# A change to a kernel

A Trainium2 kernel in Tile for eight cores. Each change is traced through the code before it is run; then its result is given, and at the end why.

## The inputs

From the reference program:

~~~python
D_MODEL = 2048
BATCH = 1
SEQ = 256
DEPTH = 1
GRID_W = 64
N_MEM = 256
HEAD_DIM = 128
NA_HEADS = 8
NA_WIN_ROWS = 8
NA_WIN_COLS = 16
SG_GROUPS = 4
SG_CHUNK = 128
MEM_HEADS = 4
D_NA = NA_HEADS * HEAD_DIM
D_SG = SG_GROUPS * HEAD_DIM
D_MEM = MEM_HEADS * HEAD_DIM
D_MIX = D_NA + D_SG + D_MEM
D_IN = 3 * D_NA + 2 * D_SG + D_MEM
D_FF = 5632
EPS = 1e-6
NEG_INF = -1e30
kernel_name = "hybrid_natten_gmlp_memxattn_macaron"
_drawn_inputs = setup_float32
def setup_float32(seed: int = 0) -> dict:
    key = jax.random.key(0)
    ks = jax.random.split(key, 32)
    L = DEPTH
    def nrm(k, shape, scale):
        return jax.random.normal(k, shape, jnp.float32) * scale
    def gain(k, shape):
        return 1.0 + 0.05 * jax.random.normal(k, shape, jnp.float32)
    return {
        "x": nrm(ks[0], (BATCH, SEQ, D_MODEL), 1.0),
        "mem": nrm(ks[1], (BATCH, N_MEM, D_MODEL), 1.0),
        "ffn1_norm_pre": gain(ks[2], (L, D_MODEL)),
        "ffn1_w_gate_up": nrm(ks[3], (L, D_MODEL, 2 * D_FF), D_MODEL ** -0.5),
        "ffn1_w_down": nrm(ks[4], (L, D_FF, D_MODEL), D_FF ** -0.5),
        "ffn1_norm_post": gain(ks[5], (L, D_MODEL)),
        "mix_norm_pre": gain(ks[6], (L, D_MODEL)),
        "mem_norm": gain(ks[7], (L, D_MODEL)),
        "w_in": nrm(ks[8], (L, D_MODEL, D_IN), D_MODEL ** -0.5),
        "w_mem_kv": nrm(ks[9], (L, D_MODEL, 2 * D_MEM), D_MODEL ** -0.5),
        "na_rpb": nrm(ks[10], (L, NA_HEADS, 2 * NA_WIN_ROWS - 1, 2 * NA_WIN_COLS - 1), 0.1),
        "sg_ln_gain": gain(ks[11], (L, SG_GROUPS, HEAD_DIM)),
        "sg_ln_bias": nrm(ks[12], (L, SG_GROUPS, HEAD_DIM), 0.02),
        "sg_w_spatial": nrm(ks[13], (L, SG_GROUPS, SG_CHUNK, SG_CHUNK), SG_CHUNK ** -0.5),
        "sg_b_spatial": nrm(ks[14], (L, SG_GROUPS, SG_CHUNK), 0.02),
        "out_norm_na": gain(ks[15], (L, D_NA)),
        "out_norm_sg": gain(ks[16], (L, D_SG)),
        "out_norm_mem": gain(ks[17], (L, D_MEM)),
        "w_out": nrm(ks[18], (L, D_MIX, D_MODEL), D_MIX ** -0.5),
        "mix_norm_post": gain(ks[19], (L, D_MODEL)),
        "ffn2_norm_pre": gain(ks[20], (L, D_MODEL)),
        "ffn2_w_gate_up": nrm(ks[21], (L, D_MODEL, 2 * D_FF), D_MODEL ** -0.5),
        "ffn2_w_down": nrm(ks[22], (L, D_FF, D_MODEL), D_FF ** -0.5),
        "ffn2_norm_post": gain(ks[23], (L, D_MODEL)),
        "final_norm": gain(ks[24], (L, D_MODEL)),
    }
def setup_float32(seed=0):
    import zlib
    import numpy as np
    out = dict(_drawn_inputs(seed))
    spreads = {}
    factors = {'sg_ln_gain': 3.228,
     'sg_ln_bias': 8.0,
     'sg_b_spatial': 8.0,
     'out_norm_sg': 3.215,
     'out_norm_mem': 3.365,
     'ffn2_norm_post': 3.634}
    for name, (base, spread) in spreads.items():
        noise = np.random.default_rng([zlib.crc32(name.encode()), seed]).standard_normal(out[name].shape)
        drawn = base * np.exp(spread * noise) if base else spread * noise
        out[name] = __import__('jax').numpy.asarray(drawn.astype(out[name].dtype))
    for name, factor in factors.items():
        out[name] = (out[name] * factor).astype(out[name].dtype)
    return out
def setup_inputs():
    return {k: jnp.asarray(v).astype(jnp.bfloat16) for k, v in setup_float32(0).items()}
~~~

## The kernel

This version passes the check below.

~~~python
from concourse import bass, mybir
BF = mybir.dt.bfloat16
F32 = mybir.dt.float32
A = mybir.AluOpType
AF = mybir.ActivationFunctionType
AX = mybir.AxisListType
ALL = [list(range(8))]
D = 2048
KT = 16
EPS = 1e-6
NEG = -1e30
SCALE = 128 ** -0.5
def input_shard_spec():
    return {}
class K:
    def __init__(self, tc, ins, out):
        self.tc, self.nc, self.ins, self.out = tc, tc.nc, ins, out
    def consts(self):
        nc, cp = self.nc, self.cp
        self.ident = cp.tile([128, 128], BF, name="ident")
        nc.gpsimd.memset(self.ident[:], 0.0)
        nc.gpsimd.affine_select(out=self.ident[:], in_=self.ident[:], compare_op=A.not_equal, fill=1.0,
                                base=0, pattern=[[-1, 128]], channel_multiplier=1)
        self.flip = cp.tile([128, 128], BF, name="flip")
        nc.gpsimd.memset(self.flip[:], 0.0)
        for s in (63, 191):
            nc.gpsimd.affine_select(out=self.flip[:], in_=self.flip[:], compare_op=A.not_equal, fill=1.0,
                                    base=-s, pattern=[[1, 128]], channel_multiplier=1)
        nc.gpsimd.memset(self.flip[0:64, 64:128], 0.0)
        nc.gpsimd.memset(self.flip[64:128, 0:64], 0.0)
        self.bd = cp.tile([128, 16, 8], F32, name="bd")
        nc.gpsimd.memset(self.bd[:], 1.0 / D)
        nc.gpsimd.affine_select(out=self.bd[:], in_=self.bd[:], compare_op=A.is_ge, fill=0.0,
                                base=0, pattern=[[-8, 16], [0, 8]], channel_multiplier=1)
        nc.gpsimd.affine_select(out=self.bd[:], in_=self.bd[:], compare_op=A.is_ge, fill=0.0,
                                base=7, pattern=[[8, 16], [0, 8]], channel_multiplier=-1)
        self.mhalf = cp.tile([128, 16], F32, name="mhalf")
        nc.gpsimd.memset(self.mhalf[:], -0.5)
        self.bd16 = cp.tile([128, 16], F32, name="bd16")
        nc.gpsimd.tensor_scalar(out=self.bd16[:], in0=self.bd[:, :, 0], scalar1=D / 8.0, scalar2=None, op0=A.mult)
        self.ones128 = cp.tile([128, 128], F32, name="ones128")
        nc.gpsimd.memset(self.ones128[:], 1.0)
        self.ones = cp.tile([128, 1], BF, name="ones")
        nc.gpsimd.memset(self.ones[:], 1.0)
    def load(self, us, out, in_):
        self.loads.append((us, out, in_))
    def pull(self, us, after=None):
        while self.loads and us > 0:
            t, o, i = self.loads.pop(0)
            us -= t
            d = self.nc.sync.dma_start(out=o, in_=i)
            if after is not None:
                self.tc.add_manual_dep(d.ins, after.ins.name, mybir.DependencyInfo(
                    mybir.DependencyClass.Sync, mybir.DependencyReason.DATA), reason="load behind exchange")
                after = None
    def load_x(self):
        nc, cp, q = self.nc, self.cp, self.nc.sync
        self.rows = cp.tile([16, 128], BF, name="rows")
        self.xin = [self.xp.tile([128, D], BF, name="xin") for _ in range(2)]
        q.dma_start(out=self.xin[0][:, 0:1024], in_=self.ins["x"][0, 0:128, 0:1024])
        q.dma_start(out=self.xin[0][:, 1024:2048], in_=self.ins["x"][0, 0:128, 1024:2048])
        q.dma_start(out=self.rows[0:16, :], in_=self.ins["ffn1_norm_pre"][0].rearrange("(k f) -> k f", f=128))
    def load_x1(self):
        self.nc.sync.dma_start(out=self.xin[1][:], in_=self.ins["x"][0, 128:256, :])
    def load_small1(self):
        nc, cp, ins, pid, grp = self.nc, self.cp, self.ins, self.pid, self.grp
        q = nc.sync
        self.rows2 = cp.tile([64, 128], BF, name="rows2")
        nc.gpsimd.memset(self.rows2[:], 0.0)
        q.dma_start(out=self.rows2[0:16, :], in_=ins["mem_norm"][0].rearrange("(k f) -> k f", f=128))
        q.dma_start(out=self.rows2[32:33, :], in_=ins["out_norm_na"][0:1, bass.ds(pid * 128, 128)])
        q.dma_start(out=self.rows2[33:34, :], in_=ins["out_norm_sg"][0:1, bass.ds(grp * 128, 128)])
        q.dma_start(out=self.rows2[34:35, :], in_=ins["out_norm_mem"][0:1, bass.ds(grp * 128, 128)])
        self.xres = []
        for hf in range(2):
            t = cp.tile([128, 256], BF, name=f"xres{hf}")
            q.dma_start(out=t[:], in_=ins["x"][0, bass.ds(pid * 16 + hf * 128, 16), :].rearrange("t (c f) -> t c f", f=256))
            self.xres.append(t)
        self.g = {}
        self.load_gain("ffn1_norm_post")
        self.load_gain("mix_norm_pre")
    def load_gain(self, n):
        t = self.cp.tile([128, 256], BF, name="g_" + n)
        a = self.ins[n][0, 0:1]
        self.nc.sync.dma_start(out=t[:], in_=bass.AP(a.tensor, 0, [[0, 16], [256, 8], [1, 256]]))
        self.g[n] = t
    def load_small2(self):
        nc, cp, ins, pid, grp = self.nc, self.cp, self.ins, self.pid, self.grp
        q = nc.sync
        self.lng = cp.tile([128, 128], BF, name="lng")
        self.lnb = cp.tile([128, 128], BF, name="lnb")
        self.bsb = cp.tile([128, 128], BF, name="bsb")
        self.wsr = cp.tile([128, 128], BF, name="wsr")
        for t, n in ((self.lng, "sg_ln_gain"), (self.lnb, "sg_ln_bias"), (self.bsb, "sg_b_spatial")):
            q.dma_start(out=t[:], in_=ins[n][0, bass.ds(grp, 1), :].broadcast_to([128, 128]))
        q.dma_start(out=self.wsr[:], in_=ins["sg_w_spatial"][0, bass.ds(grp, 1), :, :].rearrange("o p q -> (o p) q"))
        self.bmr = []
        a = ins["na_rpb"][0, bass.ds(pid, 1), 0:1, 0:1]
        for hf in range(2):
            t = cp.tile([128, 4, 64], BF, name=f"bmr{hf}")
            for rr in range(2):
                r = hf * 2 + rr
                src = bass.AP(a.tensor, a.offset + ((7 - r) * 31 - 48), [[1, 64], [31, 4], [1, 64]])
                q.dma_start(out=t[rr * 64:(rr + 1) * 64], in_=src)
            self.bmr.append(t)
        for n in ("mix_norm_post", "ffn2_norm_pre", "ffn2_norm_post", "final_norm"):
            self.load_gain(n)
    def col_gains(self, rows, name):
        nc = self.nc
        n = rows.shape[0]
        ps = self.ptp.tile([128, n], BF, name="tp")
        nc.tensor.transpose(ps[:], rows[:], self.ident[0:n, 0:n])
        t = self.cp.tile([128, n], F32, name=name)
        nc.vector.tensor_copy(t[:], ps[:])
        return t
    def prep_late(self):
        nc, cp = self.nc, self.cp
        ps = self.ptp.tile([128, 128], BF, name="tp")
        nc.tensor.transpose(ps[:], self.wsr[:], self.ident[:])
        self.wsT = cp.tile([128, 128], BF, name="wsT")
        nc.scalar.copy(self.wsT[:], ps[:])
        self.bm = []
        for hf in range(2):
            psb = self.ptp.tile([128, 256], F32, name="tp")
            nc.tensor.matmul(psb[:], self.flip[:], self.bmr[hf][:].rearrange("p a b -> p (a b)"), start=True, stop=True)
            t = cp.tile([128, 4, 64], F32, name=f"bm{hf}")
            nc.scalar.copy(t[:].rearrange("p a b -> p (a b)"), psb[:])
            for rr in range(2):
                v = t[rr * 64:(rr + 1) * 64]
                nc.gpsimd.affine_select(out=v[:, :, 16:64], in_=v[:, :, 16:64], compare_op=A.is_gt, fill=NEG,
                                        base=8 - 16, pattern=[[0, 4], [-1, 48]], channel_multiplier=1)
                nc.gpsimd.affine_select(out=v[:, :, 0:48], in_=v[:, :, 0:48], compare_op=A.is_ge, fill=NEG,
                                        base=8, pattern=[[0, 4], [1, 48]], channel_multiplier=-1)
            self.bm.append(t)
    def rsqrt(self, dst, src, n=1):
        self.nc.gpsimd.tensor_tensor(out=dst, in0=src, in1=self.mhalf[:, 0:n], op=A.pow)
    def transpose_x(self, hf, xT, gcol):
        nc = self.nc
        x = self.xin[hf]
        for k4 in range(4):
            ps = self.pacc.tile([128, 4, 128], BF, name="acc")
            for kk in range(4):
                k = k4 * 4 + kk
                nc.tensor.transpose(ps[:, kk, :], x[:, k * 128:(k + 1) * 128], self.ident[:])
            o = xT[:, k4 * 4:k4 * 4 + 4, hf * 128:(hf + 1) * 128]
            if k4 % 2 == 0:
                nc.vector.tensor_tensor(out=o, in0=ps[:], in1=gcol[:, k4 * 4:k4 * 4 + 4].unsqueeze(2).broadcast_to([128, 4, 128]), op=A.mult)
            else:
                for kk in range(4):
                    k = k4 * 4 + kk
                    nc.scalar.activation(o[:, kk, :], ps[:, kk, :], AF.Copy, scale=gcol[:, k:k + 1])
    def tok_r(self, x):
        nc = self.nc
        ss = self.sm.tile([128, 4], F32, name="nss")
        for i in range(2):
            j = self.bp.tile([128, 8, 128], BF, name="part", bufs=3)
            nc.scalar.activation(j[:].rearrange("p a b -> p (a b)"), x[:, i * 1024:(i + 1) * 1024], AF.Square, accum_out=ss[:, i:i + 1])
        nc.vector.tensor_tensor(out=ss[:, 2:3], in0=ss[:, 0:1], in1=ss[:, 1:2], op=A.add)
        nc.vector.tensor_scalar(out=ss[:, 1:2], in0=ss[:, 2:3], scalar1=1.0 / D, scalar2=EPS, op0=A.mult, op1=A.add)
        self.rsqrt(ss[:, 2:3], ss[:, 1:2])
        return ss[:, 2:3]
    def bcast_r(self, r, rbc):
        nc = self.nc
        dg = self.sm.tile([128, 128], F32, name="dg")
        nc.vector.tensor_scalar(out=dg[:], in0=self.ident[:], scalar1=r, scalar2=None, op0=A.mult)
        ps = self.ptp.tile([128, 128], F32, name="tp")
        nc.tensor.matmul(ps[:], self.ones128[:], dg[:], start=True, stop=True)
        nc.vector.tensor_copy(rbc, ps[:])
    def load_gu(self, wgu_d, first):
        nc, pid = self.nc, self.pid
        wgu = self.wp.tile([128, 16, 2, 704], BF, name="wgu")
        v = wgu_d[0].rearrange("(k p) (h f) -> p k h f", p=128, h=2)
        for k in range(16):
            if first and k == 4:
                self.load_x1()
            self.load(1.04, wgu[:, k], v[:, k, :, bass.ds(pid * 704, 704)])
        return wgu
    def load_wd(self, wd_d):
        nc, pid = self.nc, self.pid
        wd = self.wp.tile([128, 6, 2048], BF, name="wd")
        for j in range(5):
            self.load(1.59, wd[:, j, :], wd_d[0, bass.ds(pid * 704 + 64 + j * 128, 128), :])
        self.load(0.8, wd[64:128, 5, :], wd_d[0, bass.ds(pid * 704, 64), :])
        return wd
    def gu(self, wgu, xk, rbc, hT, hf):
        nc = self.nc
        bank = [self.pacc.tile([128, 4, 128], F32, name="acc") for _ in range(3)]
        place = [(0, 0), (0, 1), (0, 2), (0, 3), (2, 0), (2, 1), (1, 0), (1, 1), (1, 2), (1, 3), (2, 2)]
        first, last = {0: 0, 1: 6, 2: 4}, {0: 3, 1: 9, 2: 10}
        wf = wgu[:].rearrange("p k h f -> p k (h f)")
        def mm(k, n):
            b, q = place[n]
            nc.tensor.matmul(bank[b][:, q, :], wf[:, k, n * 128:(n + 1) * 128], xk(k),
                             start=(k == 0 and first[b] == n), stop=(k == 15 and last[b] == n))
        for k in range(12):
            for n in range(11):
                mm(k, n)
            yield
        for b in (0, 2, 1):
            for k in range(12, 16):
                for n in range(11):
                    if place[n][0] == b:
                        mm(k, n)
            if b:
                yield
        tok = slice(hf * 128, hf * 128 + 128)
        t = self.sm.tile([128, 6, 128], F32, name="gt")
        t2 = self.sm.tile([128, 5, 128], F32, name="gt2")
        s = self.sm.tile([128, 6, 128], F32, name="gs")
        def scale(o, i, n):
            nc.vector.tensor_tensor(out=o, in0=i, in1=rbc.unsqueeze(1).broadcast_to([128, n, 128]), op=A.mult)
        scale(t[:, 0:4, :], bank[0][:], 4)
        scale(t[:, 4:6, :], bank[2][:, 0:2, :], 2)
        nc.scalar.activation(s[0:64, 0:5, :], t[64:128, 0:5, :], AF.Silu)
        nc.scalar.activation(s[64:128, 0:5, :], t[0:64, 1:6, :], AF.Silu)
        nc.scalar.activation(s[64:128, 5, :], t[0:64, 0, :], AF.Silu)
        scale(t2[:, 0:4, :], bank[1][:], 4)
        scale(t2[:, 4:5, :], bank[2][:, 2:3, :], 1)
        nc.vector.tensor_tensor(out=hT[:, 0:5, tok], in0=s[:, 0:5, :], in1=t2[:], op=A.mult)
        nc.vector.tensor_tensor(out=hT[64:128, 5, tok], in0=s[64:128, 5, :], in1=t[64:128, 5, :], op=A.mult)
    def down(self, wd, hT, hf, sems):
        nc, cc = self.nc, self.cc
        wv = wd[:].rearrange("p j (c i f) -> p j i c f", c=8, i=2)
        recv = self.recv[hf]
        for i in range(2):
            part = self.bp.tile([128, 8, 128], BF, name="part", bufs=3)
            for q in range(2):
                ps = self.pacc.tile([128, 512], F32, name="acc")
                for j in range(6):
                    lo = 0 if j < 5 else 64
                    nc.tensor.matmul(ps[:], hT[lo:128, j, hf * 128:(hf + 1) * 128],
                                     wv[lo:128, j, i, q * 4:(q + 1) * 4, :], start=(j == 0), stop=(j == 5))
                    if j == 2:
                        yield
                o = part[:, q * 4:(q + 1) * 4, :].rearrange("p c f -> p (c f)")
                if q == 0:
                    nc.scalar.copy(o, ps[:])
                else:
                    nc.scalar.copy(o[:, 0:256], ps[:, 0:256])
                    self.ev = nc.vector.tensor_copy(o[:, 256:512], ps[:, 256:512])
                if q == 1:
                    inc = cc.remote_dma_broadcast_einops(recv[:, :, i, :], part[:], remote_sem=sems[i],
                                                         rearrange="R (S p) c f -> S (p c) R f")
                    cc.wait_inc(sems[i], inc, acquire=[recv[:, :, i, :]])
                yield
    def row_r(self, cols, w):
        nc = self.nc
        ps = self.ptp.tile([128, 1], F32, name="tp")
        for n, c in enumerate(cols):
            nc.tensor.matmul(ps[:], self.bd[:].rearrange("p a b -> p (a b)"), c, start=(n == 0), stop=(n == len(cols) - 1))
        t = self.sm.tile([128, 2], F32, name="rr", bufs=2)
        nc.vector.tensor_scalar(out=t[:, 0:1], in0=ps[:], scalar1=w ** -2, scalar2=EPS * w ** -2, op0=A.mult, op1=A.add)
        self.rsqrt(t[:, 1:2], t[:, 0:1])
        return t[:, 1:2]
    def pre_res(self, hres, gnext):
        t = self.cp.tile([128, 256], F32, name="hresg", bufs=2)
        self.nc.gpsimd.tensor_tensor(out=t[:], in0=hres[:], in1=gnext[:], op=A.mult)
        return t
    def chain(self, src, gpost, gnext, hres, hresg, w, sems, dst, rdst, keep, final):
        nc, cc = self.nc, self.cc
        ss = self.sm.tile([128, 4], F32, name="css", bufs=2)
        fg = self.sm.tile([128, 256], F32, name="fg", bufs=2)
        kind, f = src
        for i in range(2):
            sl = slice(i * 128, i * 128 + 128)
            if kind == "sum":
                ps = self.pacc.tile([128, 128], F32, name="acc")
                for r in range(8):
                    nc.tensor.matmul(ps[:], self.ident[:], f[:, r, i, :], start=(r == 0), stop=(r == 7))
                fi = ps[:]
            else:
                fi = f[:, sl]
            junk = self.sm.tile([128, 256], BF, name="junkc", bufs=2)
            nc.scalar.activation(junk[:, sl], fi, AF.Square, accum_out=ss[:, i:i + 1])
            nc.vector.tensor_tensor(out=fg[:, sl], in0=fi, in1=gpost[:, sl], op=A.mult)
        yield
        fgp = self.sm.tile([128, 256], F32, name="fgp", bufs=2)
        nc.vector.tensor_tensor(out=fgp[:], in0=fg[:], in1=gnext[:], op=A.mult)
        r = self.row_r([ss[:, 0:1], ss[:, 1:2]], w)
        h = self.cp.tile([128, 256], F32, name=keep, bufs=2)
        if final:
            hg = self.sm.tile([128, 256], F32, name="s", bufs=2)
        else:
            hg = self.sm.tile([128, 256], BF, name="hg", bufs=2)
        if not final:
            nc.vector.scalar_tensor_tensor(out=hg[:], in0=fgp[:], scalar=r, in1=hresg[:], op0=A.mult, op1=A.add)
        nc.vector.scalar_tensor_tensor(out=h[:], in0=fg[:], scalar=r, in1=hres[:], op0=A.mult, op1=A.add)
        if final:
            nc.vector.scalar_tensor_tensor(out=hg[:], in0=fgp[:], scalar=r, in1=hresg[:], op0=A.mult, op1=A.add)
        junk = self.sm.tile([128, 256], BF, name="junkc", bufs=2)
        yield
        if final:
            nc.scalar.activation(junk[:], h[:], AF.Square, accum_out=ss[:, 2:3])
            r2 = self.row_r([ss[:, 2:3]], 1.0)
            o = self.bp.tile([128, 256], BF, name="fin", bufs=2)
            nc.vector.tensor_scalar(out=o[:], in0=hg[:], scalar1=r2, scalar2=None, op0=A.mult)
            inc = cc.remote_dma_broadcast_einops(dst[:], o[:], remote_sem=sems[0], repeat="R p f -> S p R f")
            cc.wait_inc(sems[0], inc, acquire=[dst[:]])
            yield
            return
        snd = self.bp.tile([128, 16, 8, 2], BF, name="snd", bufs=2)
        for i in range(2):
            ps = self.ptp.tile([128, 16, 8], BF, name="tp")
            nc.tensor.transpose(ps[:].rearrange("p t c -> p (t c)"), hg[:, i * 128:(i + 1) * 128], self.ident[:])
            if i == 0:
                nc.scalar.copy(snd[:, :, :, i], ps[:])
            else:
                self.ev = nc.vector.tensor_copy(snd[:, :, :, i], ps[:])
        inc = cc.remote_dma_broadcast_einops(dst[:], snd[:].rearrange("p t c i -> p (t c i)"), remote_sem=sems[0],
                                             repeat="R p f -> S p R f")
        cc.wait_inc(sems[0], inc, acquire=[dst[:]])
        nc.scalar.activation(junk[:], h[:], AF.Square, accum_out=ss[:, 2:3])
        yield
        r2 = self.row_r([ss[:, 2:3]], 1.0)
        m16 = self.sm.tile([128, 16], F32, name="m16", bufs=2)
        nc.vector.tensor_scalar(out=m16[:], in0=self.bd16[:], scalar1=r2, scalar2=None, op0=A.mult)
        yield
        ps = self.ptp.tile([128, 16], F32, name="tp")
        nc.tensor.matmul(ps[:], self.ones128[:], m16[:], start=True, stop=True)
        r16 = self.bp.tile([128, 16], F32, name="r16", bufs=2)
        nc.vector.tensor_copy(r16[:], ps[:])
        inc = cc.remote_dma_broadcast_einops(rdst, r16[:], remote_sem=sems[1], repeat="R p f -> S p R f")
        cc.wait_inc(sems[1], inc, acquire=[rdst])
        self.hout = h
        yield
    def load_mixer(self, parts):
        nc, pid, grp = self.nc, self.pid, self.grp
        w = self.ins["w_in"][0].rearrange("(k p) f -> p k f", p=128)
        if 0 in parts:
            self.win = self.wp.tile([128, 6, 16, 128], BF, name="win")
        offs = (pid * 128, pid * 128 + 1024, pid * 128 + 2048, grp * 128 + 3072, grp * 128 + 3584, grp * 128 + 4096)
        for s in parts:
            for k in (0, 8):
                self.load(1.46, self.win[:, s, k:k + 8], w[:, k:k + 8, bass.ds(offs[s], 128)])
    def load_mem(self):
        nc, grp = self.nc, self.grp
        wk = self.ins["w_mem_kv"][0].rearrange("(k p) f -> p k f", p=128)
        self.memx = []
        for hf in range(2):
            t = self.xp.tile([128, D], BF, name="xin")
            self.load(1.57, t[:], self.ins["mem"][0, hf * 128:(hf + 1) * 128, :])
            self.memx.append(t)
    def load_wkv(self):
        nc, grp = self.nc, self.grp
        wk = self.ins["w_mem_kv"][0].rearrange("(k p) f -> p k f", p=128)
        self.wkv = self.wp.tile([128, 2, 16, 128], BF, name="wkv")
        for s, off in enumerate((grp * 128, grp * 128 + 512)):
            for k in (0, 8):
                self.load(1.46, self.wkv[:, s, k:k + 8], wk[:, k:k + 8, bass.ds(off, 128)])
    def load_wout(self):
        nc, pid = self.nc, self.pid
        w = self.ins["w_out"][0].rearrange("(k p) f -> p k f", p=128)
        self.wout = self.wp.tile([128, 16, 256], BF, name="wout")
        for k in range(0, 16, 8):
            self.load(1.57, self.wout[:, k:k + 8], w[:, k:k + 8, bass.ds(pid * 256, 256)])
    def mem_norm(self):
        for hf in range(2):
            r = self.tok_r(self.memx[hf])
            self.nc.vector.tensor_scalar(out=self.memx[hf][:], in0=self.memx[hf][:], scalar1=r, scalar2=None, op0=A.mult)
    def mem_T(self):
        nc = self.nc
        self.memT = self.bp.tile([128, 16, 256], BF, name="xT")
        for hf in range(2):
            x = self.memx[hf]
            for k4 in range(4):
                ps = self.ptp.tile([128, 4, 128], BF, name="tp")
                for kk in range(4):
                    k = k4 * 4 + kk
                    nc.tensor.transpose(ps[:, kk, :], x[:, k * 128:(k + 1) * 128], self.ident[:])
                o = self.memT[:, k4 * 4:k4 * 4 + 4, hf * 128:(hf + 1) * 128]
                nc.vector.tensor_tensor(out=o, in0=ps[:], in1=self.gcol2[:, k4 * 4:k4 * 4 + 4].unsqueeze(2).broadcast_to([128, 4, 128]), op=A.mult)
                yield
    def mem_kv(self):
        nc = self.nc
        memT = self.memT
        self.kmT = self.cp.tile([128, 256], BF, name="kmT")
        self.vm = self.cp.tile([128, 2, 128], BF, name="vm")
        ps = self.pacc.tile([128, 256], F32, name="acc")
        for k in range(16):
            nc.tensor.matmul(ps[:], self.wkv[:, 0, k, :], memT[:, k, :], start=(k == 0), stop=(k == 15))
            if k % 4 == 3:
                yield
        nc.scalar.copy(self.kmT[:], ps[:])
        ps = self.pacc.tile([128, 2, 128], F32, name="acc")
        for m in range(2):
            for k in range(16):
                nc.tensor.matmul(ps[:, m, :], memT[:, k, m * 128:(m + 1) * 128], self.wkv[:, 1, k, :],
                                 start=(k == 0), stop=(k == 15))
                if k % 8 == 7:
                    yield
        nc.scalar.copy(self.vm[:], ps[:])
    def proj_na(self, hf):
        nc = self.nc
        xk = self.xn1[:, hf].rearrange("p r (t k) -> p k (r t)", k=16)
        rb = self.rn1[:, hf].rearrange("p r t -> p (r t)")
        ps = self.pacc.tile([128, 2, 128], F32, name="acc")
        for s in range(2):
            for k in range(16):
                nc.tensor.matmul(ps[:, s, :], self.win[:, s, k, :], xk[:, k, :], start=(k == 0), stop=(k == 15))
                if k % 8 == 7:
                    yield
        nc.vector.tensor_tensor(out=self.qkv[:, 0:2, hf, :], in0=ps[:], in1=rb.unsqueeze(1).broadcast_to([128, 2, 128]), op=A.mult)
        ps = self.pacc.tile([128, 128], F32, name="acc")
        for k in range(16):
            nc.tensor.matmul(ps[:], xk[:, k, :], self.win[:, 2, k, :], start=(k == 0), stop=(k == 15))
            if k == 7:
                yield
        nc.scalar.copy(self.qkv[:, 2, hf, :], ps[:])
        yield
    def select_unit(self):
        nc = self.nc
        self.xsel = self.bp.tile([128, 16, 256], BF, name="xT")[:, 0:8].rearrange("p a b -> p (a b)")
        nc.vector.tensor_copy(self.xsel[:], self.xn1[:, bass.ds(self.half, 1)].rearrange("p o r f -> p (o r f)"))
        self.rsel = self.sm.tile([128, 128], F32, name="rsel")
        nc.vector.tensor_copy(self.rsel[:], self.rn1[:, bass.ds(self.half, 1)].rearrange("p o r t -> p (o r t)"))
        self.rcol = self.sm.tile([128, 1], F32, name="rcol")
        j = self.sm.tile([128, 128], F32, name="dg")
        nc.vector.tensor_tensor_reduce(out=j[:], in0=self.rsel[:], in1=self.ident[:], scale=1.0, scalar=0.0,
                                       op0=A.mult, op1=A.add, accum_out=self.rcol[:])
    def proj_unit(self):
        nc = self.nc
        xk = self.xsel.rearrange("p (r t k) -> p k (r t)", k=16, r=8)
        ps = self.pacc.tile([128, 128], F32, name="acc")
        for k in range(16):
            nc.tensor.matmul(ps[:], self.win[:, 5, k, :], xk[:, k, :], start=(k == 0), stop=(k == 15))
            if k == 7:
                yield
        self.qm = self.sm.tile([128, 128], BF, name="qm")
        nc.vector.tensor_tensor(out=self.qm[:], in0=ps[:], in1=self.rsel[:], op=A.mult)
        yield
        self.gs = self.sm.tile([128, 6, 128], F32, name="gs")
        self.uv = self.gs[:, 4:6].rearrange("p a b -> p (a b)")
        ps = self.pacc.tile([128, 128], F32, name="acc")
        for k in range(16):
            nc.tensor.matmul(ps[:], xk[:, k, :], self.win[:, 4, k, :], start=(k == 0), stop=(k == 15))
            if k == 7:
                yield
        nc.scalar.activation(self.uv[:, 128:256], ps[:], AF.Copy, scale=self.rcol[:])
        yield
        ps = self.pacc.tile([128, 128], F32, name="acc")
        for k in range(16):
            nc.tensor.matmul(ps[:], self.win[:, 3, k, :], xk[:, k, :], start=(k == 0), stop=(k == 15))
            if k == 7:
                yield
        nc.vector.tensor_tensor(out=self.uv[:, 0:128], in0=ps[:], in1=self.rsel[:], op=A.mult)
        yield
    def attn(self, slot):
        nc = self.nc
        ps = self.pacc.tile([128, 256], F32, name="acc")
        s = self.sm.tile([128, 256], F32, name="s", bufs=2)
        if slot < 2:
            nc.tensor.matmul(ps[:], self.qkv[:, 0, slot, :], self.qkv[:, 1].rearrange("p a b -> p (a b)"), start=True, stop=True)
            nc.vector.scalar_tensor_tensor(out=s[:], in0=ps[:], scalar=SCALE, in1=self.bm[slot][:].rearrange("p a b -> p (a b)"),
                                           op0=A.mult, op1=A.add)
            v, gcol, src = self.qkv[:, 2], 32, s
        else:
            nc.tensor.matmul(ps[:], self.qm[:], self.kmT[:], start=True, stop=True)
            v, gcol, src = self.vm[:], 34, ps
        st = self.sm.tile([128, 4], F32, name="st", bufs=2)
        nc.vector.tensor_reduce(out=st[:, 0:1], in_=src[:], axis=AX.X, op=A.max, negate=True)
        sc = 1.0
        if slot == 3:
            nc.vector.tensor_scalar(out=st[:, 0:1], in0=st[:, 0:1], scalar1=SCALE, scalar2=None, op0=A.mult)
            sc = SCALE
        p = self.sm.tile([128, 256], BF, name="p", bufs=2)
        nc.scalar.activation(p[:], src[:], AF.Exp, bias=st[:, 0:1], scale=sc, accum_out=st[:, 1:2])
        nc.vector.reciprocal(st[:, 2:3], st[:, 1:2])
        pn = self.sm.tile([128, 256], BF, name="pn", bufs=2)
        if slot < 2:
            nc.vector.scalar_tensor_tensor(out=pn[:], in0=p[:], scalar=st[:, 2:3], in1=self.rn1[:].rearrange("p h r t -> p (h r t)"),
                                           op0=A.mult, op1=A.mult)
        else:
            nc.vector.tensor_scalar(out=pn[:], in0=p[:], scalar1=st[:, 2:3], scalar2=None, op0=A.mult)
        yield
        pst = self.ptp.tile([128, 2, 128], BF, name="tp")
        for m in range(2):
            nc.tensor.transpose(pst[:, m, :], pn[:, m * 128:(m + 1) * 128], self.ident[:])
        pT = self.sm.tile([128, 2, 128], BF, name="pT", bufs=2)
        nc.vector.tensor_copy(pT[:], pst[:])
        yield
        ps = self.pacc.tile([128, 128], F32, name="acc")
        for m in range(2):
            nc.tensor.matmul(ps[:], v[:, m, :], pT[:, m, :], start=(m == 0), stop=(m == 1))
        yield from self.emit_y(ps[:], gcol, slot)
    def emit_y(self, yT, gcol, slot):
        nc, cc = self.nc, self.cc
        self.evy = nc.vector.tensor_scalar(out=self.ysend[:, slot, :], in0=yT, scalar1=self.gcol2[:, gcol:gcol + 1], scalar2=None, op0=A.mult)
        sem = self.sem_y[slot]
        inc = cc.remote_dma_broadcast_einops(self.yall[:, :, slot, :], self.ysend[:, slot, :], remote_sem=sem,
                                             repeat="R p f -> S p R f")
        cc.wait_inc(sem, inc, acquire=[self.yall[:, :, slot, :]])
        sq = self.sm.tile([128, 128], BF, name="sq", bufs=2)
        nc.scalar.activation(sq[:], yT, AF.Square)
        yield
        ps = self.ptp.tile([128, 1], F32, name="tp")
        nc.tensor.matmul(ps[:], sq[:], self.ones[:], start=True, stop=True)
        nc.vector.tensor_copy(self.sst[:, slot:slot + 1], ps[:])
        yield
    def spatial(self):
        nc = self.nc
        x = self.uv
        c0 = (2 / 3.141592653589793) ** 0.5
        tt = self.sm.tile([128, 6, 128], F32, name="gt")
        a, b, c = [tt[:, 2 * n:2 * n + 2].rearrange("p a b -> p (a b)") for n in range(3)]
        nc.scalar.activation(a, x, AF.Square)
        nc.vector.tensor_scalar(out=b, in0=a, scalar1=c0 * 0.044715, scalar2=c0, op0=A.mult, op1=A.add)
        nc.vector.tensor_tensor(out=c, in0=b, in1=x, op=A.mult)
        th, y2 = [self.gs[:, 2 * n:2 * n + 2].rearrange("p a b -> p (a b)") for n in range(2)]
        nc.scalar.activation(th, c, AF.Tanh)
        nc.vector.scalar_tensor_tensor(out=y2, in0=th, scalar=1.0, in1=x, op0=A.add, op1=A.mult)
        bs = self.sm.tile([128, 6], F32, name="bs")
        nc.vector.bn_stats(bs[:], y2[:, 128:256])
        mv = self.sm.tile([128, 4], F32, name="mv")
        nc.vector.bn_aggr(mv[:, 0:2], bs[:])
        nc.vector.tensor_scalar(out=mv[:, 2:3], in0=mv[:, 1:2], scalar1=4 * EPS, scalar2=None, op0=A.add)
        self.rsqrt(mv[:, 3:4], mv[:, 2:3])
        v1 = self.sm.tile([128, 128], F32, name="v1")
        nc.vector.tensor_scalar(out=v1[:], in0=y2[:, 128:256], scalar1=mv[:, 0:1], scalar2=mv[:, 3:4], op0=A.subtract, op1=A.mult)
        v2 = self.sm.tile([128, 128], F32, name="v2")
        nc.vector.tensor_tensor(out=v2[:], in0=v1[:], in1=self.lng[:], op=A.mult)
        vn = self.sm.tile([128, 128], BF, name="vn")
        nc.vector.tensor_tensor(out=vn[:], in0=v2[:], in1=self.lnb[:], op=A.add)
        yield
        psm = self.pacc.tile([128, 128], F32, name="acc")
        nc.tensor.matmul(psm[:], vn[:], self.wsT[:], start=True, stop=True)
        mx = self.sm.tile([128, 128], F32, name="v1")
        nc.vector.tensor_tensor(out=mx[:], in0=psm[:], in1=self.bsb[:], op=A.add)
        ysg = self.sm.tile([128, 128], F32, name="v2")
        nc.vector.scalar_tensor_tensor(out=ysg[:], in0=mx[:], scalar=0.5, in1=y2[:, 0:128], op0=A.mult, op1=A.mult)
        yield from self.emit_y(ysg[:], 33, 2)
    def send_ss(self):
        nc, cc = self.nc, self.cc
        inc = cc.remote_dma_broadcast_einops(self.ssall[:], self.sst[:], remote_sem=self.sem_ss, repeat="R p f -> S p R f")
        cc.wait_inc(self.sem_ss, inc, acquire=[self.ssall[:]])
    def branch_r(self, hf):
        nc = self.nc
        t = self.sm.tile([128, 8], F32, name=f"br{hf}")
        v = self.ssall[:].rearrange("p (g n) s -> p s n g", n=2)
        nc.vector.tensor_reduce(out=t[:, 0:1], in_=self.ssall[:, :, hf], axis=AX.X, op=A.add)
        nc.vector.tensor_reduce(out=t[:, 1:3], in_=v[:, 2:4, hf, :], axis=AX.X, op=A.add)
        nc.vector.tensor_scalar(out=t[:, 3:4], in0=t[:, 0:1], scalar1=1.0 / 1024, scalar2=EPS, op0=A.mult, op1=A.add)
        nc.vector.tensor_scalar(out=t[:, 4:6], in0=t[:, 1:3], scalar1=1.0 / 512, scalar2=EPS, op0=A.mult, op1=A.add)
        r = self.sm.tile([128, 3], F32, name=f"brr{hf}")
        self.rsqrt(r[:], t[:, 3:6], 3)
        return r
    def out_half(self, hf, r, sem):
        nc, cc = self.nc, self.cc
        ps0 = self.pacc.tile([128, 256], F32, name="acc")
        ps1 = self.pacc.tile([128, 256], F32, name="acc")
        ps2 = self.pacc.tile([128, 256], F32, name="acc")
        for h in range(8):
            nc.tensor.matmul(ps0[:], self.yall[:, h, hf, :], self.wout[:, h, :], start=(h == 0), stop=(h == 7))
        for b in range(2):
            o = ps1[:] if b == 0 else ps2[:]
            for g in range(4):
                nc.tensor.matmul(o, self.yall[:, 2 * g + hf, 2 + b, :], self.wout[:, 8 + 4 * b + g, :], start=(g == 0), stop=(g == 3))
        t0 = self.sm.tile([128, 256], F32, name="s", bufs=2)
        nc.scalar.activation(t0[:], ps0[:], AF.Copy, scale=r[:, 0:1])
        t1 = self.sm.tile([128, 256], F32, name="s", bufs=2)
        nc.vector.scalar_tensor_tensor(out=t1[:], in0=ps1[:], scalar=r[:, 1:2], in1=t0[:], op0=A.mult, op1=A.add)
        o = self.bp.tile([128, 256], BF, name="osnd")
        self.evo = nc.vector.scalar_tensor_tensor(out=o[:], in0=ps2[:], scalar=r[:, 2:3], in1=t1[:], op0=A.mult, op1=A.add)
        dst = self.orecv[hf]
        inc = cc.remote_dma_broadcast_einops(dst[:], o[:], remote_sem=sem, rearrange="R (S p) f -> S (p R) f")
        cc.wait_inc(sem, inc, acquire=[dst[:]])
        yield
    def store(self, hf):
        for r in range(8):
            self.nc.sync.dma_start(out=self.out[0, hf * 128 + r * 16:hf * 128 + r * 16 + 16, :].rearrange("t (c f) -> t c f", c=8),
                                   in_=self.gat[hf][:, r, :])
    def run(self):
        nc, tc, ins, cc = self.nc, self.tc, self.ins, self.cc
        pid = nc.partition_id()
        self.pid = pid
        self.grp = pid // 2
        self.half = pid % 2
        with tc.manual_schedule():
            self.body()
    def body(self):
        nc, tc, ins, cc = self.nc, self.tc, self.ins, self.cc
        s = iter(cc.sems)
        sem_d = [[next(s), next(s)] for _ in range(4)]
        sem_c = [[next(s), next(s)] for _ in range(6)]
        self.sem_y = [next(s) for _ in range(4)]
        self.sem_ss = next(s)
        sem_o = [next(s), next(s)]
        self.loads = []
        nc.scalar.preload_act_table_set("silu_and_others")
        self.load_x()
        self.consts()
        wgu1 = self.load_gu(ins["ffn1_w_gate_up"], True)
        self.pull(99)
        self.load_small1()
        wd1 = self.load_wd(ins["ffn1_w_down"])
        self.load_mem()
        gcol = self.col_gains(self.rows, "gcol")
        xT = self.bp.tile([128, 16, 256], BF, name="xT")
        self.transpose_x(0, xT, gcol)
        rx = self.cp.tile([128, 2, 128], F32, name="rx")
        hT = self.bp.tile([128, 6, 256], BF, name="hT")
        ga = self.gu(wgu1, lambda k: xT[:, k, 0:128], rx[:, 0], hT, 0)
        gb = self.gu(wgu1, lambda k: xT[:, k, 128:256], rx[:, 1], hT, 1)
        take(ga, 6)
        self.transpose_x(1, xT, gcol)
        take(ga, 2)
        for hf in range(2):
            self.bcast_r(self.tok_r(self.xin[hf]), rx[:, hf])
        self.pull(99)
        self.load_wkv()
        self.load_mixer((0, 1, 2))
        self.load_mixer((5, 4, 3))
        self.load_wout()
        take(ga)
        take(gb, 6)
        self.load_small2()
        self.gcol2 = self.col_gains(self.rows2, "gcol2")
        self.mem_norm()
        hres = self.xres
        hresg = [self.pre_res(hres[hf], self.g["mix_norm_pre"]) for hf in range(2)]
        take(gb, 6)
        def ch1(hf):
            return self.chain(("sum", self.recv[hf]), self.g["ffn1_norm_post"], self.g["mix_norm_pre"], hres[hf], hresg[hf], 0.5,
                              sem_c[hf], self.xn1[:, hf], self.rn1[:, hf], "h1", False)
        da, db, ca, cb = self.down(wd1, hT, 0, sem_d[0]), self.down(wd1, hT, 1, sem_d[1]), ch1(0), ch1(1)
        take(da, 4)
        self.pull(2.5, self.ev)
        take(da)
        self.pull(3, self.ev)
        take(gb)
        take(ca, 1)
        self.prep_late()
        wgu2 = self.load_gu(ins["ffn2_w_gate_up"], False)
        nc.scalar.preload_act_table_set("exp_and_others")
        self.qkv = self.cp.tile([128, 3, 2, 128], BF, name="qkv")
        self.ysend = self.bp.tile([128, 4, 128], BF, name="ysend")
        self.sst = self.bp.tile([128, 4], F32, name="sst")
        mt = self.mem_T()
        mk = self.mem_kv()
        take(ca, 1)
        take(mt, 2)
        take(ca, 1)
        self.pull(4, self.ev)
        take(db, 1)
        take(ca, 1)
        take(db, 1)
        take(ca)
        h1a = self.hout
        take(db, 2)
        self.pull(2.5, self.ev)
        take(db)
        self.pull(3, self.ev)
        wd2 = self.load_wd(ins["ffn2_w_down"])
        take(mt)
        take(cb, 1)
        take(mk, 1)
        take(cb, 1)
        take(mk, 2)
        take(cb, 1)
        self.pull(6, self.ev)
        take(mk, 1)
        take(cb, 1)
        take(mk, 1)
        take(cb)
        h1b = self.hout
        hs = [h1a, h1b]
        take(mk)
        take(self.proj_na(0))
        take(self.proj_na(1))
        self.select_unit()
        na0, na1 = self.attn(0), self.attn(1)
        pu = self.proj_unit()
        take(na0, 1)
        take(na1, 1)
        take(pu, 3)
        take(na0, 1)
        take(pu, 1)
        take(na1, 1)
        take(na0, 1)
        self.pull(6, self.evy)
        take(pu, 2)
        mm = self.attn(3)
        take(mm, 1)
        take(na1, 1)
        take(na0)
        take(na1)
        take(pu)
        sp = self.spatial()
        take(sp, 1)
        take(mm)
        take(sp)
        self.send_ss()
        self.pull(4, self.evy)
        nc.scalar.preload_act_table_set("silu_and_others")
        hresg = [self.pre_res(hs[hf], self.g["ffn2_norm_pre"]) for hf in range(2)]
        r = [self.branch_r(hf) for hf in range(2)]
        def ch2(hf):
            return self.chain(("sb", self.orecv[hf]), self.g["mix_norm_post"], self.g["ffn2_norm_pre"], hs[hf], hresg[hf], 1.0,
                              sem_c[2 + hf], self.xn2[hf], self.rn2[:, hf], "h2", False)
        take(self.out_half(0, r[0], sem_o[0]))
        take(self.out_half(1, r[1], sem_o[1]))
        self.pull(2, self.evo)
        ca, cb = ch2(0), ch2(1)
        take(ca, 2)
        take(cb, 1)
        take(ca, 1)
        take(cb, 1)
        take(ca, 1)
        take(cb, 1)
        self.pull(99, self.ev)
        take(ca)
        h2a = self.hout
        hT2 = self.bp.tile([128, 6, 256], BF, name="hT")
        xk = [x[:].rearrange("p r (t k) -> p k (r t)", k=16) for x in self.xn2]
        ga, gb = [self.gu(wgu2, lambda k, hf=hf: xk[hf][:, k, :], self.rn2[:, hf].rearrange("p r t -> p (r t)"), hT2, hf) for hf in range(2)]
        take(ga, 1)
        take(cb, 1)
        take(ga, 1)
        take(cb)
        h2 = [h2a, self.hout]
        hresg = [self.pre_res(h2[hf], self.g["final_norm"]) for hf in range(2)]
        take(ga)
        take(gb)
        def ch3(hf):
            return self.chain(("sum", self.recv[hf]), self.g["ffn2_norm_post"], self.g["final_norm"], h2[hf], hresg[hf], 0.5,
                              sem_c[4 + hf], self.gat[hf], None, "h1", True)
        take(self.down(wd2, hT2, 0, sem_d[2]))
        db, ca = self.down(wd2, hT2, 1, sem_d[3]), ch3(0)
        take(db, 4)
        take(ca, 1)
        take(db, 1)
        take(ca, 1)
        take(db, 1)
        take(ca)
        take(db)
        self.store(0)
        take(ch3(1))
        self.store(1)
def take(gen, n=10 ** 9):
    for _ in range(n):
        if next(gen, gen) is gen:
            return
def kernel(tc, ins, outs):
    k = K(tc, ins, outs[0])
    with tc.sbuf_pool(name="cp", bufs=1) as k.cp, tc.sbuf_pool(name="wp", bufs=1) as k.wp, \
            tc.sbuf_pool(name="xp", bufs=2) as k.xp, tc.sbuf_pool(name="bp", bufs=1) as k.bp, \
            tc.sbuf_pool(name="sm", bufs=1) as k.sm, tc.sbuf_pool(name="rp", bufs=1) as rp, \
            tc.psum_pool(name="pacc", bufs=6) as k.pacc, tc.psum_pool(name="ptp", bufs=2) as k.ptp:
        k.recv = [rp.tile([128, 8, 2, 128], BF, name=f"recv{i}") for i in range(2)]
        k.xn1 = rp.tile([128, 2, 8, 256], BF, name="xn1")
        k.xn2 = [k.xn1[:, 0], k.xn1[:, 1]]
        k.rn1 = rp.tile([128, 2, 8, 16], F32, name="rn1")
        k.rn2 = rp.tile([128, 2, 8, 16], F32, name="rn2")
        k.yall = rp.tile([128, 8, 4, 128], BF, name="yall")
        k.ssall = rp.tile([128, 8, 4], F32, name="ssall")
        k.orecv = [rp.tile([128, 256], BF, name=f"orecv{i}") for i in range(2)]
        yf = k.yall[:].rearrange("p r s f -> p (r s f)")
        k.gat = [yf[:, i * 2048:(i + 1) * 2048].rearrange("p (r f) -> p r f", r=8) for i in range(2)]
        outs_ = [t[:] for t in (*k.recv, k.xn1, k.rn1, k.rn2, k.yall, k.ssall, *k.orecv)]
        with tc.collective(replica_groups=ALL, shared_outs=outs_, sems=28) as k.cc:
            k.run()
~~~

## The check

Each version is built for the chip and then run in the instruction-level simulator with its race detector on. The run must end, and the outputs must be finite and agree with the reference within bounds. A version can fail by a data race, a semaphore race, a deadlock, NaN or inf, wrong values, a read of memory that it has not written, or a refusal by the build. The simulator fills memory that was never written with NaN and refuses most reads of bytes that still belong to an earlier tile. Tile gives a tile its slot at its first write; tiles of one tag take their slots in the order in which the code first writes them, while other ready work may be reordered; a deadlock over slots is found when the kernel is built.

## Change 1, to the kernel above

~~~diff
--- before.py
+++ after.py
@@ -60,6 +60,7 @@
         q.dma_start(out=self.xin[0][:, 0:1024], in_=self.ins["x"][0, 0:128, 0:1024])
         q.dma_start(out=self.xin[0][:, 1024:2048], in_=self.ins["x"][0, 0:128, 1024:2048])
         q.dma_start(out=self.rows[0:16, :], in_=self.ins["ffn1_norm_pre"][0].rearrange("(k f) -> k f", f=128))
+        self.load_x1()
     def load_x1(self):
         self.nc.sync.dma_start(out=self.xin[1][:], in_=self.ins["x"][0, 128:256, :])
     def load_small1(self):
@@ -171,8 +172,6 @@
         wgu = self.wp.tile([128, 16, 2, 704], BF, name="wgu")
         v = wgu_d[0].rearrange("(k p) (h f) -> p k h f", p=128, h=2)
         for k in range(16):
-            if first and k == 4:
-                self.load_x1()
             self.load(1.04, wgu[:, k], v[:, k, :, bass.ds(pid * 704, 704)])
         return wgu
     def load_wd(self, wd_d):
@@ -330,8 +329,8 @@
             self.win = self.wp.tile([128, 6, 16, 128], BF, name="win")
         offs = (pid * 128, pid * 128 + 1024, pid * 128 + 2048, grp * 128 + 3072, grp * 128 + 3584, grp * 128 + 4096)
         for s in parts:
-            for k in (0, 8):
-                self.load(1.46, self.win[:, s, k:k + 8], w[:, k:k + 8, bass.ds(offs[s], 128)])
+            for k in range(0, 16, 4):
+                self.load(0.73, self.win[:, s, k:k + 4], w[:, k:k + 4, bass.ds(offs[s], 128)])
     def load_mem(self):
         nc, grp = self.nc, self.grp
         wk = self.ins["w_mem_kv"][0].rearrange("(k p) f -> p k f", p=128)
@@ -345,8 +344,8 @@
         wk = self.ins["w_mem_kv"][0].rearrange("(k p) f -> p k f", p=128)
         self.wkv = self.wp.tile([128, 2, 16, 128], BF, name="wkv")
         for s, off in enumerate((grp * 128, grp * 128 + 512)):
-            for k in (0, 8):
-                self.load(1.46, self.wkv[:, s, k:k + 8], wk[:, k:k + 8, bass.ds(off, 128)])
+            for k in range(0, 16, 4):
+                self.load(0.73, self.wkv[:, s, k:k + 4], wk[:, k:k + 4, bass.ds(off, 128)])
     def load_wout(self):
         nc, pid = self.nc, self.pid
         w = self.ins["w_out"][0].rearrange("(k p) f -> p k f", p=128)
@@ -565,9 +564,8 @@
         cc.wait_inc(sem, inc, acquire=[dst[:]])
         yield
     def store(self, hf):
-        for r in range(8):
-            self.nc.sync.dma_start(out=self.out[0, hf * 128 + r * 16:hf * 128 + r * 16 + 16, :].rearrange("t (c f) -> t c f", c=8),
-                                   in_=self.gat[hf][:, r, :])
+        v = self.out[0, hf * 128:hf * 128 + 128, :].rearrange("(r t) (c f) -> (t c) r f", r=8, c=8)
+        self.nc.sync.dma_start(out=v, in_=self.gat[hf][:])
     def run(self):
         nc, tc, ins, cc = self.nc, self.tc, self.ins, self.cc
         pid = nc.partition_id()
@@ -589,84 +587,84 @@
         self.load_x()
         self.consts()
         wgu1 = self.load_gu(ins["ffn1_w_gate_up"], True)
+        wd1 = self.load_wd(ins["ffn1_w_down"])
         self.pull(99)
-        self.load_small1()
-        wd1 = self.load_wd(ins["ffn1_w_down"])
-        self.load_mem()
         gcol = self.col_gains(self.rows, "gcol")
         xT = self.bp.tile([128, 16, 256], BF, name="xT")
         self.transpose_x(0, xT, gcol)
+        self.transpose_x(1, xT, gcol)
         rx = self.cp.tile([128, 2, 128], F32, name="rx")
         hT = self.bp.tile([128, 6, 256], BF, name="hT")
         ga = self.gu(wgu1, lambda k: xT[:, k, 0:128], rx[:, 0], hT, 0)
         gb = self.gu(wgu1, lambda k: xT[:, k, 128:256], rx[:, 1], hT, 1)
-        take(ga, 6)
-        self.transpose_x(1, xT, gcol)
-        take(ga, 2)
-        for hf in range(2):
-            self.bcast_r(self.tok_r(self.xin[hf]), rx[:, hf])
-        self.pull(99)
+        rr = [self.tok_r(self.xin[hf]) for hf in range(2)]
+        for k in range(12):
+            take(ga, 1)
+            take(gb, 1)
+            if k in (7, 9):
+                self.bcast_r(rr[k // 9], rx[:, k // 9])
+        self.load_small1()
+        self.load_mixer((0, 1, 2))
+        self.pull(2.0)
+        self.load_mem()
         self.load_wkv()
-        self.load_mixer((0, 1, 2))
         self.load_mixer((5, 4, 3))
         self.load_wout()
         take(ga)
-        take(gb, 6)
-        self.load_small2()
-        self.gcol2 = self.col_gains(self.rows2, "gcol2")
-        self.mem_norm()
+        take(gb)
+        wgu2 = self.load_gu(ins["ffn2_w_gate_up"], False)
+        nc.scalar.preload_act_table_set("exp_and_others")
         hres = self.xres
         hresg = [self.pre_res(hres[hf], self.g["mix_norm_pre"]) for hf in range(2)]
-        take(gb, 6)
         def ch1(hf):
             return self.chain(("sum", self.recv[hf]), self.g["ffn1_norm_post"], self.g["mix_norm_pre"], hres[hf], hresg[hf], 0.5,
                               sem_c[hf], self.xn1[:, hf], self.rn1[:, hf], "h1", False)
         da, db, ca, cb = self.down(wd1, hT, 0, sem_d[0]), self.down(wd1, hT, 1, sem_d[1]), ch1(0), ch1(1)
-        take(da, 4)
-        self.pull(2.5, self.ev)
-        take(da)
-        self.pull(3, self.ev)
-        take(gb)
-        take(ca, 1)
-        self.prep_late()
-        wgu2 = self.load_gu(ins["ffn2_w_gate_up"], False)
-        nc.scalar.preload_act_table_set("exp_and_others")
         self.qkv = self.cp.tile([128, 3, 2, 128], BF, name="qkv")
         self.ysend = self.bp.tile([128, 4, 128], BF, name="ysend")
         self.sst = self.bp.tile([128, 4], F32, name="sst")
-        mt = self.mem_T()
-        mk = self.mem_kv()
+        take(da, 4)
+        self.pull(2.6, self.ev)
+        take(da)
+        self.pull(2.6, self.ev)
+        take(db, 3)
         take(ca, 1)
-        take(mt, 2)
+        take(db, 1)
+        self.pull(1.4, self.ev)
         take(ca, 1)
-        self.pull(4, self.ev)
+        take(db, 1)
+        take(ca, 1)
+        self.pull(1.4, self.ev)
         take(db, 1)
         take(ca, 1)
         take(db, 1)
         take(ca)
         h1a = self.hout
-        take(db, 2)
-        self.pull(2.5, self.ev)
         take(db)
-        self.pull(3, self.ev)
+        self.pull(3.6, self.ev)
         wd2 = self.load_wd(ins["ffn2_w_down"])
-        take(mt)
+        pa = self.proj_na(0)
         take(cb, 1)
-        take(mk, 1)
+        take(pa, 1)
         take(cb, 1)
-        take(mk, 2)
+        take(pa, 2)
         take(cb, 1)
         self.pull(6, self.ev)
-        take(mk, 1)
+        self.load_small2()
+        take(pa, 1)
         take(cb, 1)
-        take(mk, 1)
+        take(pa, 1)
         take(cb)
         h1b = self.hout
+        take(pa)
+        self.gcol2 = self.col_gains(self.rows2, "gcol2")
+        self.mem_norm()
+        take(self.mem_T())
         hs = [h1a, h1b]
-        take(mk)
-        take(self.proj_na(0))
         take(self.proj_na(1))
         self.select_unit()
+        self.prep_late()
+        take(self.mem_kv())
         na0, na1 = self.attn(0), self.attn(1)
         pu = self.proj_unit()
         take(na0, 1)
~~~

### Trace

1. The hunks in order.
- `load_x` now calls `load_x1`, and `load_gu` no longer does. Tag `xin` (pool `xp`, 2 slots), sync queue.
- `load_mixer`, `load_wkv`: four DMAs of 4 k-rows per part instead of two of 8. Tiles `win`, `wkv`; queue costs 0.73.
- `store`: one DMA per half, DRAM view `(t c) r f`, source `gat[hf]`.
- `body`, first part: `wd1` is pulled with `wgu1`; both `transpose_x` come first; both `tok_r` come together (tag `nss`); `ga` and `gb` interleave (tag `acc`, 6 banks); `bcast_r` runs at k = 7, 9 (tags `dg`, `tp`).
- `body`, rest: new `pull` budgets and load order. `load_small1`, `load_small2`, `col_gains(rows2)`, `mem_norm`, `mem_T`, `prep_late`, `mem_kv` and `proj_na(0)` move.

2. `load_x1`. In the old code it was issued directly inside `load_gu`, before the queued `wgu` loads were pulled. It now precedes `consts`; `xin[0]` is still written first. The effect is nil.

3. Split loads. `range(0, 16, 4)` covers k 0:4 to 12:16 with matching source slices. A part costs 4 × 0.73 = 2.92, the same as 2 × 1.46.

4. `store`. `gat[hf]` is [128, 8, 256] with partition `(t c)` and sender r. The DRAM offset is (r·16+t)·2048 + c·256 + f. The t step 2048 equals 8 × 256, so `(t c)` merges into 128 entries of step 256. For r = 0, p = 9: token 1, column 256. For r = 7, p = 127: token 127, column 1792. These are the elements the eight old DMAs named, each once.

5. Tag `nss`. `ss = self.sm.tile([128, 4], F32, name="nss")` sits in pool `sm` with `bufs=1` and no override, so there is one slot. `tok_r` returns the view `ss[:, 2:3]`. The new line `rr = [self.tok_r(self.xin[hf]) for hf in range(2)]` makes both tiles before either result is consumed. Can the second tile get the slot? Its first write is `nc.scalar.activation(..., AF.Square, accum_out=ss[:, i:i + 1])` on ScalarE. The slot frees only after the last reader of the first tile, `nc.vector.tensor_scalar(out=dg[:], in0=self.ident[:], scalar1=r, ...)` in `bcast_r(rr[0], ...)` at k = 7, on VectorE. The old code ran `bcast_r(self.tok_r(...))` per half, so that reader was written before the next tile's first write.

6. VectorE in written order: `tok_r(0)` add and tensor_scalar; `tok_r(1)` add `ss[:, 2:3] = ss[:, 0:1] + ss[:, 1:2]` and tensor_scalar; then nothing during k = 0..7, since `gu` emits only matmuls there; then the `dg` op of `bcast_r(rr[0])`. The Trainium skill, page "PSUM — Partial Sum Buffer", states that the ScalarE and VectorE queues are strict FIFO. With written order kept, a cycle closes. The `tok_r(1)` add waits on the ScalarE Square, the Square waits on the `nss` slot, the slot waits on the `dg` op, and the `dg` op stands behind the add in the VectorE queue.

7. Is written order kept? The `dg` op needs only `ident` and the first `rsqrt`, so a scheduler free to reorder ready work could issue it ahead of the blocked add and free the slot. But `run` wraps the whole body in `with tc.manual_schedule():`, and the kernel sets its order by hand through `take`. The lines defining `manual_schedule` are not printed. By its name and use, the written order is the issue order, and then the cycle of step 6 holds on every core.

8. Tag `acc`. `ga` takes three banks and `gb` three, filling all six. The eight transpose tiles before them are released by their VectorE and ScalarE readers, all written earlier. `bcast_r` uses `ptp`, so it needs no seventh bank. `k // 9` gives 0 at k = 7 and 1 at k = 9, both ahead of the epilogue reads of `rx`. Each bank has one `start=True`, unchanged. `take(ga)` finishes its epilogue before `gb` writes `gt`, `gt2`, `gs`. No second cycle arises here.

9. Load queue against first reads. The queue order is win0, win1, win2 (12 entries), memx (2), wkv (8), win5, win4, win3 (12), wout (2), wgu2 (16), wd2.
- `pull(2.0)`: 3 entries.
- `pull(2.6)` twice: 4 each, total 11.
- `pull(1.4)`: the twelfth win entry leaves 0.67, then memx0.
- `pull(1.4)`: memx1.
- `pull(3.6)`: 5 wkv entries.
- `pull(6)`: 9 entries, 3 of wkv, 4 of win5, 2 of win4.

`proj_na(0)` reads win0..2 after all twelve are issued. `mem_norm` and `mem_kv` come after memx and wkv.

10. `proj_unit` after that. Its yields: 1 at k = 7 of win5, 2 after `qm`, 3 at k = 7 of win4, 4 after `uv[:, 128:256]`. `take(pu, 3)` reads win4 k = 0..7, which the two pulled entries cover. `take(pu, 1)` then runs `self.win[:, 4, k, :]` for k = 8..15. The entries k 8:12 and 12:16 are still queued until `self.pull(6, self.evy)`, two takes later. These matmuls therefore read bytes of `win` that no DMA has yet written in program order. This is a second fault, an unwritten read, met only at run time.

11. Remaining moves. `load_small1` precedes `pre_res` and the `chain` reads of `g` and `xres`. `load_small2` precedes `prep_late`, which precedes `attn(0)` reading `bm`. `gcol2` is written before `mem_T`. The memx tiles take the `xin` slots after `transpose_x` and `tok_r`, both written earlier. `memT` holds the single `xT` slot, and `select_unit` writes `xsel` under the same tag `xT`, on VectorE, before `take(self.mem_kv())` reads `memT`. In the old code `take(mk)` came first. Now the `xsel` copy waits for the `mem_kv` matmuls. On TensorE those stand behind `prep_late`, which beyond operands loaded or built earlier (the `load_small2` loads among them) needs only ScalarE copies and free `tp` slots. The evacuations of `mem_kv` are on ScalarE, and its `acc` slots were freed by earlier readers. This one resolves without a cycle.

12. Weighing. The `nss` cycle is independent of timing once written order holds, and a deadlock over slots is found at build, before any simulation. It ranks first. The unwritten read of win4 ranks second and would be met if the builder moved the `dg` op forward. The forecast is a deadlock reported at build, with a pass very unlikely in either case.

Verdict before the run: it deadlocks (chance of passing: 3 in 100).

### Result

The version deadlocked.

~~~text
concourse.bass_interp.DeadlockException: Deadlock detected!
Tile nss_273 (needed by I-275, InstActivation from kernel.py::158) is waiting for a slot of tag 'nss' (without tag= or offset=, a tile's tag is its name) of pool 'sm' (bufs=1); all of that tag's slots are held by nss_265.
If the tiles on a line above must be live at the same time, raise bufs= for their tag or give some of them another tag.
Core 0, ins I-277, InstActivation from kernel.py::158 deadlocked waiting for instruction I-275, InstActivation from kernel.py::158 to start in instruction I-277
Core 0, ins I-278, InstTensorTensor from kernel.py::159 deadlocked waiting for instruction I-275, InstActivation from kernel.py::158 to complete in instruction I-278
Core 0, ins I-278, InstTensorTensor from kernel.py::159 deadlocked waiting for instruction I-277, InstActivation from kernel.py::158 to complete in instruction I-278
Core 0, ins I-279, InstTensorScalarPtr from kernel.py::160 deadlocked waiting for instruction I-277, InstActivation from kernel.py::158 to complete in instruction I-279
Core 0, ins I-279, InstTensorScalarPtr from kernel.py::160 deadlocked waiting for instruction I-278, InstTensorTensor from kernel.py::159 to complete in instruction I-279
Core 0, ins I-280, InstTensorTensor from kernel.py::137 deadlocked waiting for instruction I-278, InstTensorTensor from kernel.py::159 to complete in instruction I-280
Core 0, ins I-280, InstTensorTensor from kernel.py::137 deadlocked waiting for instruction I-279, InstTensorScalarPtr from kernel.py::160 to complete in instruction I-280
Core 0, ins I-464, InstTensorScalarPtr from kernel.py::166 deadlocked waiting for instruction I-279, InstTensorScalarPtr from kernel.py::160 to start in instruction I-464
Core 0, ins I-466, InstMatmult from kernel.py::168 deadlocked waiting for instruction I-464, InstTensorScalarPtr from kernel.py::166 to complete in instruction I-466
Core 0, ins I-467, InstTensorCopy from kernels/tile_own_3f6798fa
~~~

## Trying a fix

Steps 5 to 7 found it: `nss_273`, needed by Square I-275, waits for `nss_265`, whose reader is I-464, the `dg` op, queued behind I-279. Two results need `bufs=2`. Step 10's `win4` gap needs eleven entries from `pull(6, self.ev)`: a budget above 10 × 0.73 = 7.3, so 7.5.

~~~diff
--- before.py
+++ after.py
@@ -153,5 +153,5 @@
     def tok_r(self, x):
         nc = self.nc
-        ss = self.sm.tile([128, 4], F32, name="nss")
+        ss = self.sm.tile([128, 4], F32, name="nss", bufs=2)
         for i in range(2):
             j = self.bp.tile([128, 8, 128], BF, name="part", bufs=3)
@@ -650,5 +650,5 @@
         take(pa, 2)
         take(cb, 1)
-        self.pull(6, self.ev)
+        self.pull(7.5, self.ev)
         self.load_small2()
         take(pa, 1)
~~~

Both statistics now have a slot, so the second Square no longer waits for `dg`. The budget 7.5 keeps 0.2 after ten entries and issues the eleventh, the last of `win4`; `win3` and `wout` still come with `pull(6, self.evy)`. The printed tiles sum to about 212,000 bytes per partition, under 208 KiB, and the new slot adds a few bytes. The main doubt is `xsel` waiting for `memT`, which `mem_kv` should release without VectorE, and the moved exchanges. Chance of passing: 79 in 100.

The patched version passed the check.

The run confirms that the deadlock is gone and that `xsel` waiting for `memT` closes no cycle; the patched version was not run on a chip. The patch cures the fault and keeps the whole change. It gives up one more small slot in `sm`, and two more `win` entries are issued ahead of `load_small2`. No run tested 7.5 without the slot or the slot without 7.5, so the need for 7.5 rests on step 10's count.

## Why change 1 failed

The deciding rule comes from the message: tiles of one tag that must be live together need as many slots. The wait of the `dg` op on I-279 carries no data, so it shows that written order on VectorE was kept under `tc.manual_schedule()`. Before the change, `self.bcast_r(self.tok_r(self.xin[hf]), rx[:, hf])` protected the slot: each reader was written before the next tile's first write.

On a chip. The build stops while the instructions are being ordered, so no program exists and nothing reaches a chip.

The trace in hindsight. Steps 5 and 6 decided it. Step 7 rested on the unprinted `manual_schedule`; the message settles that doubt.

Step 11's account of `xsel` holds. The patched version keeps the order `select_unit`, `prep_late`, `mem_kv`, and it passed.

The counts of step 9 recount correctly, and so does the gap of step 10. No run showed the unwritten read: the failing version stopped before simulation, and the patched version closes the gap before `proj_unit` reads those rows.

To carry over. When a change hoists calls of a helper that returns a view of a pool tile ahead of their consumers, count the results live at once against `bufs` of that tag. Then check whether the first result's last reader stands behind the next tile's first write or anything that depends on it, in its own engine's queue or through waits on other engines. When it also changes load budgets, recount the issued entries against each first read.
